# A change to a kernel

A Trainium2 kernel in raw Bass. Each change is traced through the code before it is run; then its result is given, and at the end why.

## The inputs

From the reference program:

~~~python
D_MODEL = 1024
BATCH = 1
SEQ = 1024
DEPTH = 2
GRID_W = 64
CTX_LEN = 256
N_HEADS = 8
N_KV_HEADS = 2
HEAD_DIM = 64
GROUP = N_HEADS // N_KV_HEADS
ATTN_W = N_HEADS * HEAD_DIM
KV_W = N_KV_HEADS * HEAD_DIM
SHORT_W = 512
SHORT_K = 3
CONF_W = 512
CONF_K = 31
N_BRANCH = 3
Q_BLOCK = 128
ROPE_THETA = 10000.0
RMS_EPS = 1e-6
LN_EPS = 1e-5
SPLIT_SIZES = (ATTN_W, KV_W, KV_W, ATTN_W,
               SHORT_W, SHORT_W, SHORT_W, SHORT_W,
               CONF_W, CONF_W, CONF_W,
               N_BRANCH * D_MODEL)
D_IN = sum(SPLIT_SIZES)
K_LO = ATTN_W
V_HI = ATTN_W + 2 * KV_W
kernel_name = "hybrid_gqa_shortconv_conformer_dit_block"
_drawn_inputs = setup_inputs
def setup_inputs(seed: int = 0) -> dict:
    key = jax.random.key(seed)
    ks = jax.random.split(key, 24)
    f32 = jnp.float32
    beta = (8.0 * DEPTH) ** -0.25
    def nrm(k, shape, scale):
        return jax.random.normal(k, shape, f32) * scale
    return {
        "x": nrm(ks[0], (BATCH, SEQ, D_MODEL), 1.0),
        "c": nrm(ks[1], (BATCH, D_MODEL), 1.0),
        "ctx": nrm(ks[2], (BATCH, CTX_LEN, D_MODEL), 1.0),
        "c_ctx": nrm(ks[3], (D_MODEL,), 1.0),
        "w_mod": nrm(ks[4], (DEPTH, D_MODEL, 3 * D_MODEL), D_MODEL ** -0.5),
        "b_mod": nrm(ks[5], (DEPTH, 3 * D_MODEL), 0.02),
        "w_in": nrm(ks[6], (DEPTH, D_MODEL, D_IN), D_MODEL ** -0.5),
        "q_gain": 1.0 + nrm(ks[7], (DEPTH, HEAD_DIM), 0.02),
        "k_gain": 1.0 + nrm(ks[8], (DEPTH, HEAD_DIM), 0.02),
        "w_proj_attn": nrm(ks[9], (DEPTH, ATTN_W, D_MODEL), beta * ATTN_W ** -0.5),
        "w_short_conv": nrm(ks[10], (DEPTH, SHORT_K, SHORT_W), SHORT_K ** -0.5),
        "w_proj_short": nrm(ks[11], (DEPTH, SHORT_W, D_MODEL), beta * SHORT_W ** -0.5),
        "w_conf_dw": nrm(ks[12], (DEPTH, CONF_K, CONF_W), CONF_K ** -0.5),
        "b_conf_dw": nrm(ks[13], (DEPTH, CONF_W), 0.02),
        "conf_ln_g": 1.0 + nrm(ks[14], (DEPTH, CONF_W), 0.02),
        "conf_ln_b": nrm(ks[15], (DEPTH, CONF_W), 0.02),
        "w_proj_conf": nrm(ks[16], (DEPTH, CONF_W, D_MODEL), beta * CONF_W ** -0.5),
        "b_proj_conf": nrm(ks[17], (DEPTH, D_MODEL), 0.02),
        "w_out": nrm(ks[18], (DEPTH, D_MODEL, D_MODEL), beta * D_MODEL ** -0.5),
        "post_ln_g": 1.0 + nrm(ks[19], (DEPTH, D_MODEL), 0.02),
        "post_ln_b": nrm(ks[20], (DEPTH, D_MODEL), 0.02),
    }
def setup_inputs(seed=0):
    import zlib
    import numpy as np
    out = dict(_drawn_inputs(seed))
    spreads = {}
    factors = {'ctx': 8.0,
     'c_ctx': 6.027,
     'b_mod': 6.147,
     'q_gain': 8.0,
     'k_gain': 8.0,
     'b_conf_dw': 8.0,
     'conf_ln_g': 58.661,
     'conf_ln_b': 53.441,
     'b_proj_conf': 35.364}
    for name, (base, spread) in spreads.items():
        noise = np.random.default_rng([zlib.crc32(name.encode()), seed]).standard_normal(out[name].shape)
        drawn = base * np.exp(spread * noise) if base else spread * noise
        out[name] = __import__('jax').numpy.asarray(drawn.astype(out[name].dtype))
    for name, factor in factors.items():
        out[name] = (out[name] * factor).astype(out[name].dtype)
    return out
~~~

## The kernel

This version passes the check below. Parts that the changes do not touch are left out, as marked.

~~~python
from contextlib import ExitStack
import numpy as np
import concourse.bass as bass
from concourse import mybir
F32 = mybir.dt.float32
F32R = mybir.dt.float32r
ACT = mybir.ActivationFunctionType
ALU = mybir.AluOpType
AX_X = mybir.AxisListType.X
P = 128
D = 1024
KD = D // P
LAT, CTX = 1024, 256
TALL = LAT + CTX
NTOK = TALL // P
DEPTH = 2
GRID_W = 64
HD = 64
NKV = 2
W3 = 512
KW = W3 // P
SHORT_K, CONF_K = 3, 31
NB = 4
BW = D // NB
SPAD, CPAD = SHORT_K // 2, CONF_K // 2
ALPHA = (2.0 * DEPTH) ** 0.25
LN_EPS, RMS_EPS = 1e-5, 1e-6
HCW = CPAD + LAT + CPAD + CTX + CPAD + 1
EW = 1296
B5 = TALL * 4
TL = [TALL] + [LAT] * (DEPTH - 1)
_Q, _K, _V, _ZA = range(0, 4), [4], [5], range(6, 10)
_SB, _SC, _SH, _ZS = range(10, 14), range(14, 18), range(18, 22), range(22, 26)
_CA, _CG, _ZC = range(26, 30), range(30, 34), range(34, 38)
_GA, _GB, _GC = range(38, 46), range(46, 54), range(54, 62)
W_ORDER = [*_K, *_Q, *_V, *_GB, *_GA, *_GC, *_ZA]
for _i in range(KW):
    W_ORDER += [_CG[_i], _CA[_i]]
for _i in range(KW):
    W_ORDER += [_SC[_i], _SH[_i], _ZS[_i], _SB[_i]]
# ... lines 41 to 47 stand in the diff
GRP = 512
V_PG, V_PB, V_BPC, V_CG, V_CB, V_BDW = 0, 8, 16, 24, 28, 32
V_WS = 36
V_WC = V_WS + KW * SHORT_K
V_BM = V_WC + KW * CONF_K
NV = V_BM + 3 * KD
O_K, O_Q0, O_KT, O_Q1, O_Q2, O_Q3, O_V = range(7)
QKV_OPS = (O_K, O_Q0, O_Q1, O_Q2, O_Q3, O_V)
O_CMEAN, O_CVAR, N_OPS = 7, 8, 13
O_OMEAN, O_OVAR = (9, 11), (10, 12)
SLOT = (0, 1536)
TB = (3072, 3584)
FB = (0, 512)
PT0 = (1024, 3072)
S0 = 1536
O0 = 3584
TAPS = [t for t in range(CONF_K) if t != CPAD]
N_TAP = KW * len(TAPS)
TAPS_CONF, TAPS_SH, TAPS_SB = 12, 8, 10
def chunks(n):
    return [(c, min(512, n - c)) for c in range(0, n, 512)]
def segs(T):
    return [(0, LAT, 0)] + ([(LAT, CTX, 1)] if T > LAT else [])
def op_width(l, op):
    return TALL if l == 0 or op in (O_K, O_V, O_KT) else LAT
def group(l, g):
    return (0, GRP) if g == 0 else (GRP, TL[l] - GRP)
def halves(l):
    w = group(l, 1)[1]
    return [(0, w // 2), (w // 2, w // 2)]
def half_bank(l, h, f):
    return TB[f % 2] if h == 0 else SLOT[(J0[l] + I_OUT + 2 * KD - 2) % 2]
def op_cols(l, op):
    for g in range(2):
        if op in (O_OMEAN[g], O_OVAR[g]):
            c0, w = group(l, g)
            return [(c0 + c, m) for c, m in chunks(w)]
    return chunks(op_width(l, op))
def pieces(l, op):
    n = sum(len(op_cols(a, b)) for a in range(DEPTH) for b in range(N_OPS) if (a, b) < (l, op))
    return [(n + i, c, m) for i, (c, m) in enumerate(op_cols(l, op))]
def last_piece(l, op):
    return pieces(l, op)[-1][0]
def qkv_width(l, i):
    return TALL if i in (0, 5) else TL[l]
def wide(i):
    return W3 if I_M <= i < I_OUT else D
def tile_of(n):
    l = 0 if n < NJ else 1
    return l, n - J0[l]
def is_kept(n):
    l, i = tile_of(n)
    return l == DEPTH - 1 and i >= I_OUT + KD
def filled(l):
    return N_FILL[l] > N_G
def is_gate(n):
    l, i = tile_of(n)
# ... lines 105 to 111 stand in the diff
def chunk_base(l):
    return sum(len(gate_chunks(a)) for a in range(l)) + (N_PRE if l > 0 else 0)
def chunks_until(n):
    l, i = tile_of(n)
    if i < 0:
        return chunk_base(l) + i + 1
    return chunk_base(l) + sum(g <= i - I_G for g, _, _ in gate_chunks(l))
def att_units(l):
    u = [(t, g, 0, NTOK) for t in range(LAT // P) for g in range(NKV)]
    if TL[l] > LAT:
        u += [(t, g, LAT // P, CTX // P) for t in range(LAT // P, NTOK) for g in range(NKV)]
    return u
def unit_base(l):
    return sum(len(att_units(a)) for a in range(l))
def step_base(l):
    return sum(u[3] for a in range(l) for u in att_units(a))
def q_next(l, un, kt):
    U = att_units(l)
    long, to_short = U[un][3] > 2, un + 1 < len(U) and U[un + 1][3] == 2
    if long and kt == 8:
        v = un + 2
    elif kt == (9 if long else 1) and to_short:
        v = un + 3
    else:
        return None
    return v if v < len(U) else None
def heads_at(nk, kt):
    if nk == 2:
        return (0, 1, 2, 3) if kt == 0 else ()
    return (kt // 2,) if kt % 2 == 0 and kt < 8 else ()
def exps_at(nk, kt):
    if nk == 2:
        return (0, 1, 2, 3) if kt == 0 else ()
    return (kt // 2,) if kt % 2 == 0 and kt < 8 else ()
def score_at(h, nk):
    return S0 + (256 * h if nk == 2 else 0)
def with_bank(l, un, h):
    return h | 1 if un > 0 and att_units(l)[un - 1][3] == 2 else h
def steps_of(l):
    return [(un, kt) for un, u in enumerate(att_units(l)) for kt in range(u[3])]
def norms_at(nk, kt):
    if nk == 2:
        return (0, 1, 2, 3) if kt == 1 else ()
    return {3: (0,), 5: (1,), 7: (2,), 8: (3,)}.get(kt, ())
def q_place(l, un):
    if un < 2:
        return PT0[un]
    return S0 + (1024 if att_units(l)[un - 2][3] == 2 else 0)
def pt_table():
    out, n = {}, [0, 0]
    for l in range(DEPTH):
        for un, kt in steps_of(l):
            out[l, un, kt] = (kt % 2, n[kt % 2])
# ... lines 165 to 171 stand in the diff
    for un, kt in steps_of(l):
        points.append(((un, kt), SLICE_LAT[l][kt] if att_units(l)[un][3] > 2 else SLICE_CTX[kt]))
    points.append((("e", 0), 24))
    cols = [m for _, _, m in gate_chunks(l) for _ in range(24)]
    out, at, used, want = {}, 0, 0, 0
    for key, n in points:
        want += 512 * n
        first = at
        while used + cols[at] <= want:
            used += cols[at]
            at += 1
        out[key] = (first, at)
    out["e", 1] = (at, len(cols))
    return out
FILL = [fill_table(l) for l in range(DEPTH)]
def done_chunks(l, key):
    a, b = FILL[l][key]
    return range(a // 24, b // 24)
def done_tiles(l, key):
    ch = gate_chunks(l)
    return [ch[c][0] for c in done_chunks(l, key) if c + 1 == len(ch) or ch[c + 1][0] != ch[c][0]]
class Steps:
    def __init__(self, eng, sem):
        self.eng, self.sem, self.n = eng, sem, 0
    def done(self, ins):
        ins.then_inc(self.sem, 1)
        self.n += 1
        self.eng.wait_ge(self.sem, self.n)
def build(nc, hT_in, cvec, wmod0, wmod, w8, w4, vecs, gains, rope, ident_in, outT):
    with ExitStack() as ctx:
        def sem(name):
            return ctx.enter_context(nc.semaphore(name))
        base = [(nc.sbuf_base + 31) // 32 * 32]
        def region(nbytes):
            at = base[0]
            base[0] = at + (nbytes + 31) // 32 * 32
            return at
        def at(name, shape, dt, offset):
            return nc.alloc_sbuf_tensor_at(name, shape, dt, offset=offset)
        rU = region(2 * KD * B5)
        rY = region(2 * KW * B5)
        rW = region(6 * D * 4)
        rX = region(41984)
        rE = region(6 * EW * 4)
        rC = region(0)
        HALF = KD * B5
        Uh = at("Uh", [P, KD, TALL], F32R, rU)
        Ul = at("Ul", [P, KD, TALL], F32R, rU + HALF)
        ACC = [at(f"ACC{l}", [P, KD, t], F32, rU) for l, t in enumerate(TL)]
        Mh = [at(f"Mh{l}", [P, KD, t], F32R, rU) for l, t in enumerate(TL)]
        YAh = [at(f"YAh{l}", [P, KW, t], F32R, rU + HALF) for l, t in enumerate(TL)]
        YAl = [at(f"YAl{l}", [P, KW, t], F32R, rU + HALF + KW * t * 4) for l, t in enumerate(TL)]
        Ml = [at(f"Ml{l}", [P, KD, t], F32R, rU + HALF) for l, t in enumerate(TL)]
        wmA = [at(f"wmA{i}", [P, KD, BW], F32, o) for i, o in enumerate(
            (rU + 4 * B5, rU + 4 * B5 + 8192, rU + HALF + 4 * B5, rU + HALF + 4 * B5 + 8192,
             rX + 2 * B5, rX + 2 * B5 + 8192, rX + 2 * B5 + 16384, rE + 2 * EW * 4))]
        hL = [at(f"hL{i}", [P, TALL], F32, rY + i * B5) for i in range(KD)]
        fc = [at(f"fc{i}", [P, TALL], F32, rY + i * B5) for i in range(2)]
        sq = at("sq", [P, TALL], F32, rY + 2 * B5)
        qn = at("qn", [P, TALL], F32, rY + 3 * B5)
        qa = at("qa", [P, TALL], F32, rY + 4 * B5)
        qb = at("qb", [P, TALL], F32, rY + 5 * B5)
        raw = [at(f"raw{i}", [P, TALL], F32, rY + (6 + i) * B5) for i in range(2)]
        Pr = at("Pr", [P, 2, 4, TALL], F32, rY)
        Yh = at("Yh", [P, KW, TALL], F32R, rY)
        Yl = at("Yl", [P, KW, TALL], F32R, rY + KW * B5)
        stgP = [at(f"stgP{i}", [P, GRP], F32, rY + 4 * B5 + i * 2048) for i in range(N_PRE)]
        wmB = [at(f"wmB{i}", [P, D], F32, rY + i * 4096) for i in range(KD)]
        qo = at("qo", [P, NTOK, W3], F32, rX)
        cosT = [at("cosT0", [P, TALL], F32, rX), at("cosT1", [P, TALL], F32, rE + 2 * EW * 4)]
        sinT = [at("sinT0", [P, TALL], F32, rX + B5), at("sinT1", [P, TALL], F32, rE + 3 * EW * 4)]
        kT = at("kT", [P, NKV, TALL], F32R, rX + 20480)
        Vt = at("Vt", [P, NTOK, NKV, P], F32R, rX + 30720)
        hc = at("hc", [P, KW, HCW], F32, rX)
# ... lines 246 to 297 left out
        graw = nc.dram_tensor("graw", [max(N_FILL), P, TALL], F32, kind="Internal").ap()
# ... lines 299 to 366 left out
        s_o = sem("o_written")
        s_zl = [sem(f"z_attn_landed{i}") for i in range(2)]
        s_zs = sem("z_attn_silu")
        s_yaf = sem("y_attn_float")
        s_yast = [sem(f"y_attn_stored{i}") for i in range(2)]
        s_yal = [sem(f"y_attn_landed{i}") for i in range(2)]
        s_yah = sem("y_attn_hi")
        s_ya = sem("y_attn_ready")
        s_ybf = sem("y_short_float")
        s_ybh = sem("y_short_hi")
        s_yb = sem("y_short_ready")
        s_ycf = sem("y_conf_float")
        s_ych = sem("y_conf_hi")
        s_yc = sem("y_conf_ready")
        s_pad = sem("pads_zeroed")
        s_conv = sem("conv_tile_done")
        s_mgf = sem("merged_float")
        s_mgh = sem("merged_hi")
        s_mg = sem("merged_split")
        s_lacc = sem("ln_square_added")
        s_csum = sem("ln_sum")
        s_dev = sem("ln_deviation")
        s_lsq = sem("ln_square")
        s_std = sem("ln_std")
        s_norm = sem("ln_normalised")
        s_hact = sem("conf_activated")
        s_z = sem("z_ready")
        s_hn = sem("h_normalised")
        s_hst = sem("h_stored")
        s_outst = sem("out_stored")
        c_dve = sem("c_dve")
        block = ctx.enter_context(nc.Block())
        def wait_job(eng, n):
            eng.wait_ge(mm[n % 2], jobs_of(n))
        def wait_piece(eng, f):
            eng.wait_ge(t_free[f % 2], f // 2 + 1)
        def wait_slot(eng, n):
            eng.wait_ge(sfree[n % 2], jobs_of(n))
        @block.sync
        def _(sp):
            def load(n):
                l, i = tile_of(n)
                w = wide(i)
                if w == W3:
                    src = w4[l, i - I_M]
                elif i < 0:
                    src = w8[l, I_G + N_G + i]
                else:
                    src = w8[l, i if i < I_M else N_WIN + (i - I_OUT) % KD]
                if n >= 2:
                    sp.wait_ge(wsplit[n % 2], n // 2 * 2)
                sp.dma_start(wraw[n % 2][:, :w], src).then_inc(wland[n % 2], 16)
            for b in range(NB):
                for part in range(2):
                    sp.dma_start(wmA[2 * b + part][:], wmod0[b, part]).then_inc(s_wm[2 * b + part], 16)
                sp.dma_start(hL[2 * b][:], hT_in[2 * b]).then_inc(s_hin[2 * b], 16)
                if b == 0:
                    load(0)
                    load(1)
                sp.dma_start(hL[2 * b + 1][:], hT_in[2 * b + 1]).then_inc(s_hin[2 * b + 1], 16)
            sp.dma_start(cosT[0][:], rope[0]).then_inc(s_rope, 16)
            sp.dma_start(sinT[0][:], rope[1]).then_inc(s_rope, 16)
            sp.dma_start(gain[:], gains[0]).then_inc(s_gain, 16)
            for l in range(DEPTH):
                j0 = J0[l]
                T = TL[l]
                ahead = 2 if filled(l) else 0
                for i in range(2, I_CONF + ahead):
                    load(j0 + i)
                    if l > 0 and i == 2:
                        for t, d in enumerate((0, 1, 4, 5)):
                            sp.wait_ge(s_norm, 20 * l)
                            sp.dma_start(e[d][:, :TALL], tabs[t]).then_inc(s_tabl, 16)
                def load_mod(turn, ks):
                    if turn > 0:
                        sp.wait_ge(s_wmu, KD * turn)
# ... lines 443 to 449 stand in the diff
                        for p in range(2):
                            sp.wait_ge(s_gst[p], 8 * (chunk_base(l) - N_PRE * l + len(gate_chunks(l))))
                    sp.dma_start(e[4 + i % 2][:, :T], graw[N_G + i][:, :T]).then_inc(s_zl[i % 2], 16)
                if filled(l):
# ... lines 454 to 460 stand in the diff
                    sp.dma_start(yAd[i][:, :T], e[2 + i % 2][:, :T]).then_inc(s_yast[i % 2], 16)
                    if filled(l) and i + 2 < KW:
                        load_za(i + 2)
                if l + 1 < DEPTH:
                    for p in range(2):
                        sp.wait_ge(s_yast[p], 8 * KW * (l + 1))
                    sp.wait_ge(s_tab, 4)
# ... lines 468 to 474 stand in the diff
                def load_gate(q):
                    if q < 2:
                        sp.wait_ge(s_yb, KW * (l + 1))
                    else:
                        sp.wait_ge(s_gp, N_G * l + q - 1)
                    sp.dma_start(e[2 + q % 2][:, :T], graw[q][:, :T]).then_inc(s_gl[q % 2], 16)
                def load_ya(i):
                    if i < 2:
                        sp.wait_ge(s_lacc, 20 * l + KW)
                        for p in range(2):
                            sp.wait_ge(s_yast[p], 8 * KW * (l + 1))
                    else:
                        sp.wait_ge(s_ya, KW * l + i - 1)
                    sp.dma_start(e[i % 2][:, :T], yAd[i][:, :T]).then_inc(s_yal[i % 2], 16)
                for q in range(N_G):
                    load(j0 + I_M + q)
                    if q == 1:
                        load_gate(0)
                        load_gate(1)
                    elif q > 1:
                        load_gate(q)
                    if q == 3:
                        load_ya(0)
                        load_ya(1)
                    if q in (5, 6):
                        load_ya(q - 3)
                src = hT_in if l == 0 else hT1
                if l > 0:
                    sp.wait_ge(s_hst, 16 * 2 * KD)
                for g in range(2):
                    c0, w = group(l, g)
                    for j in range(KD):
                        for n in ([0, 1] if g == j == 0 else [g * KD + j + 1]):
                            if n < 2 * KD and not is_kept(j0 + I_OUT + n):
                                load(j0 + I_OUT + n)
                        if j >= 2:
                            sp.wait_ge(s_z, KD * (2 * l + g) + j - 1)
                        elif g == 0:
                            sp.wait_ge(s_gp, N_G * (l + 1) - 1 + j)
                        sp.dma_start(e[2 + j % 2][:, c0:c0 + w], src[j][:, c0:c0 + w]).then_inc(s_hin[j], 16)
                if l + 1 < DEPTH:
                    for n in range(j0 + NJ, J0[l + 1] + 2):
                        load(n)
            c0, w = group(DEPTH - 1, 0)
            for j in range(KD):
                sp.wait_ge(s_hn, KD * 2 * (DEPTH - 1) + j + 1)
                sp.dma_start(outT[j][:, c0:c0 + w], Z[0][:, j, :w]).then_inc(s_outst, 16)
            c0, w = group(DEPTH - 1, 1)
            for h, (x, m) in enumerate(halves(DEPTH - 1)):
                for j in range(KD):
                    sp.wait_ge(s_hn, KD * (2 * (DEPTH - 1) + 1 + h) + j + 1)
                    sp.dma_start(outT[j][:, c0 + x:c0 + x + m], Z[1][:, j, x:x + m]).then_inc(s_outst, 16)
            sp.wait_ge(s_outst, 16 * 3 * KD)
        @block.gpsimd
        def _(pool):
            latest = [0]
            def split_half(n, a):
                hi, lo = split_of(n)
                w, par, nh = wide(tile_of(n)[1]), n % 2, n // 2
                if n < 2:
                    pool.wait_ge(wland[par], 16)
                s = slice(a * w // 2, (a + 1) * w // 2)
                nc.gpsimd.tensor_copy(hi[:, s], wraw[par][:, s]).then_inc(whi[par], 1)
                pool.wait_ge(whi[par], nh * 2 + (a + 1))
                nc.gpsimd.tensor_tensor(lo[:, s], wraw[par][:, s],
                                        hi[:, s].bitcast(F32), ALU.subtract).then_inc(wsplit[par], 1)
            def split(n):
                latest[0] = n
                l, i = tile_of(n)
                par, nh = n % 2, n // 2
                pool.wait_ge(wland[par], nh * 16 + 16)
                if l == DEPTH - 1 and i >= I_OUT:
                    wait_job(pool, J0[l] + (I_M if i < I_OUT + 2 else I_OUT) - 1)
# ... lines 548 to 569 left out
            for l in range(DEPTH):
# ... lines 571 to 597 left out
                units = att_units(l)
# ... lines 599 to 604 left out
                def refill(key):
                    for g in done_tiles(l, key):
                        split(j0 + I_G + g + 2)
# ... lines 608 to 629 left out
                for n in range(I_G + N_FILL[l] + 2, I_CONF + 2):
# ... lines 631 to 636 left out
                for n in range(I_CONF + 2, I_CONF + 6):
                    split(j0 + n)
                    if l + 1 < DEPTH:
                        t = n - I_CONF - 2
# ... lines 641 to 645 left out
                for n in range(j0 + I_CONF + 6, J0[l + 1] + 2 if l + 1 < DEPTH else j0 + I_OUT + KD):
                    split(n)
        @block.tensor
        def _(pe):
# ... lines 650 to 771 left out
            for l in range(DEPTH):
# ... lines 773 to 829 left out
                def gate_slice(key):
                    for pos in range(*FILL[l][key]):
                        g, c, m = gate_chunks(l)[pos // 24]
                        gate_matmul(j0 + I_G + g, xb + pos // 24, pos % 24, c, m)
                units = att_units(l)
# ... lines 835 to 872 left out
                def pv(step):
# ... lines 874 to 878 left out
                    if kt == 0 and ub + un > 0:
                        pe.wait_ge(s_o, ub + un)
# ... lines 881 to 933 left out
                pe.wait_ge(s_o, ub + len(units))
                pe.wait_ge(f_free, xb + len(gate_chunks(l)))
                for i in range(I_G + N_FILL[l], I_CONF + 1):
                    job(j0 + i, T, Uh, Ul)
                for i in range(I_CONF + 1, I_ZC):
                    turn, half = divmod(i - I_CONF - 1, 2)
# ... lines 940 to 959 left out
                for q in range(N_G):
# ... lines 961 to 969 left out
                    job(j0 + I_M + q, T, *((YAh[l], YAl[l]) if q // 8 == 1 else (Yh, Yl)), before)
# ... lines 971 to 1002 left out
                if nxt:
                    wait_slot(pe, j0 + NJ - 2)
# ... lines 1005 to 1034 left out
        def _(act):
# ... lines 1036 to 1056 left out
            for l in range(DEPTH):
# ... lines 1058 to 1107 left out
                if l > 0:
                    act.wait_ge(s_hst, 16 * 2 * KD)
                k_hi()
                evac(3)
                square(O_Q1)
                evac(4)
                square(O_Q2)
                square(O_Q3)
                evac(5)
                gate_out(("a", 0))
                gate_out(("a", 1))
                v_hi((0, 1))
                units = att_units(l)
                ub, sb = unit_base(l), step_base(l)
                def q_hi(un):
                    at = q_place(l, un)
                    act.wait_ge(s_qt, ub + un + 1)
                    for b in range(2):
                        ins = fn(qT[un % 2][0:HD, 0].rearrange("p (a b q) -> p a b q", a=2, b=2)[:, :, b],
                                 PS[b * HD:(b + 1) * HD, at:at + 256].rearrange("p (a q) -> p a q", a=2),
                                 ACT.Copy, scale=HD ** -0.5)
                    ins.then_inc(s_qhi, 1)
                def exps(un, h):
                    g, nk = un % 2, units[un][3]
                    s0 = score_at(h, nk)
                    m = 4 * g + h
                    act.wait_ge(s_nm, 4 * (ub + un) + with_bank(l, un, h) + 1)
                    fn(Pr[:, g, h, :nk * P], PS[:, s0:s0 + nk * P], ACT.Exp, bias=nm[:, m:m + 1],
                       accum_out=rs[:, g, h:h + 1]).then_inc(s_exp, 1)
                def o_copy(un):
                    act.wait_ge(s_pv, ub + un + 1)
                    fn(ob[HD:P], PS[HD:P, O0:O0 + 512], ACT.Copy).then_inc(s_oc, 1)
                q_hi(0)
                gate_out(("a", 2))
                v_hi((2,))
                gate_out(("a", 3))
                act.wait_ge(s_q, 4 * (l + 1))
                act.wait_ge(s_kv, 2 * (l + 1))
                for h in range(4):
                    exps(0, h)
                    if h == 3:
                        q_hi(1)
                    gate_out(("p", h))
                before = []
                for step, (un, kt) in enumerate(steps_of(l)):
                    nk = units[un][3]
                    bank, n = PT[l, un, kt]
                    v = q_next(l, un, kt)
                    if kt % 2 == 0:
                        for key in before:
                            gate_out(key)
                        before = []
                        if nk > 2 and v is not None:
                            q_hi(v)
                        if un > 0 and kt == 0:
                            o_copy(un - 1)
                    act.wait_ge(pt_done[bank], n + 1)
                    fn(PTh[(sb + step) % 3][:], PS[:, PT0[bank]:PT0[bank] + 512], ACT.Copy).then_inc(pt_hi[bank], 1)
                    if nk > 2 and v is not None and kt % 2 == 1:
                        q_hi(v)
                    if un + 1 < len(units):
                        for h in exps_at(nk, kt):
                            exps(un + 1, h)
                    before.append((un, kt))
                    if nk == 2 and kt == 1:
                        for key in before:
                            gate_out(key)
                        before = []
                        if v is not None:
                            q_hi(v)
                o_copy(len(units) - 1)
                for key in before:
                    gate_out(key)
                gate_out(("e", 0))
                gate_out(("e", 1))
                for i in range(KW):
                    if filled(l):
                        act.wait_ge(s_zl[i % 2], 16 * (i // 2 + 1))
                        fn(e[4 + i % 2][:, :T], e[4 + i % 2][:, :T], ACT.Silu).then_inc(s_zs, 1)
                        continue
                    wait_job(act, j0 + I_ZA + i)
                    if i >= 2:
                        act.wait_ge(s_yaf, KW * l + i - 1)
                    fn(e[4 + i % 2][:, :T], slot(i % 2, T), ACT.Silu).then_inc(sfree[i % 2], 1)
                for p in range(2):
                    act.wait_ge(s_gst[p], 8 * (xb - N_PRE * l + len(gate_chunks(l))))
                def store_table(t):
                    act.wait_ge(s_tab, 4 + t + 1)
                    act.dma_start(tabs[t], e[4 + t % 2][:, :TALL]).then_inc(s_tabst[t % 2], 16)
                for i in range(KW):
                    n = j0 + I_CONF + 2 * i
                    wait_job(act, n)
                    if i > 0 or not filled(l):
                        wait_slot(act, n - 1)
                    fn(e[0][:, :T], slot(0, T), ACT.Sigmoid).then_inc(sfree[0], 1)
                    if l + 1 < DEPTH:
                        for t in ((0,), (1, 2), (3,), ())[i]:
                            store_table(t)
                if l + 1 < DEPTH:
                    for p in range(2):
                        act.wait_ge(s_tabst[p], 32)
                for i in range(KW):
                    n = j0 + I_SHORT + 4 * i
                    wait_job(act, n)
                    wait_slot(act, n - 1)
                    fn(e[0][:, :T], slot(0, T), ACT.Copy).then_inc(sfree[0], 1)
                    wait_job(act, n + 2)
                    if i > 0:
                        act.wait_ge(s_ybf, KW * l + i)
                    fn(e[4][:, :T], slot(0, T), ACT.Silu).then_inc(sfree[0], 1)
                    act.wait_ge(s_ybf, KW * l + i + 1)
                    fn(Yh[:, i, :T], e[3][:, :T], ACT.Copy).then_inc(s_ybh, 1)
                def silu_z(i):
                    n = j0 + I_ZC + i
                    wait_job(act, n)
                    act.wait_ge(s_conv, KW * l + i + 1)
                    fn(hc[:, i, :T], slot(i % 2, T), ACT.Silu).then_inc(sfree[i % 2], 1)
                def squares(first, srcs):
                    for n, s in enumerate(srcs):
                        act.wait_ge(s_dev, first + n + 1)
                        if n >= 2:
                            act.wait_ge(s_lacc, first + n - 1)
                        fn(e[n % 2][:, :T], s, ACT.Square).then_inc(s_lsq, 1)
                def mean(op, nt):
                    copy_pieces(op, e[4], float(KD) / nt)
                    act.sem_inc(s_mean, 1)
                def root(op, nt):
                    for f, c, n in pieces(l, op):
                        act.wait_ge(t_done, f + 1)
                        fn(e[4][:, c:c + n], tbank(f, n), ACT.Sqrt, scale=float(KD) / nt,
                           bias=eps[:]).then_inc(t_free[f % 2], 1)
                    wait_piece(act, f)
                    act.sem_inc(s_std, 1)
                silu_z(0)
                silu_z(1)
                silu_z(2)
                mean(O_CMEAN, KW)
                squares(20 * l, [cv[:, i, :T] for i in range(KW)])
                silu_z(3)
                def attn_hi(i):
                    act.wait_ge(s_yal[i % 2], 16 * (2 * l + i // 2 + 1))
                    fn(YAh[l][:, i, :T], e[i % 2][:, :T], ACT.Copy).then_inc(s_yah, 1)
                def conf_act(i):
                    act.wait_ge(s_norm, 20 * l + i + 1)
                    fn(cv[:, i, :T], cv[:, i, :T], ACT.Silu, scale=vec[:, l, V_CG + i:V_CG + i + 1],
                       bias=vec[:, l, V_CB + i:V_CB + i + 1]).then_inc(s_hact, 1)
                def conf_hi(i):
                    wait_job(act, j0 + I_M + 7)
                    act.wait_ge(s_ycf, KW * l + i + 1)
                    fn(Yh[:, i, :T], cv[:, i, :T], ACT.Copy).then_inc(s_ych, 1)
                def merged_hi(j):
                    act.wait_ge(s_mgf, KD * l + j + 1)
                    fn(Mh[l][:, j, :T], e[4 + j % 2][:, :T], ACT.Copy).then_inc(s_mgh, 1)
                wait_job(act, j0 + I_ZC + 3)
                for q in range(N_G):
                    act.wait_ge(s_gl[q % 2], 16 * (N_G // 2 * l + q // 2 + 1))
# ... lines 1264 to 1320 left out
                def early_gate(i):
# ... lines 1322 to 1325 left out
                    act.dma_start(graw[N_G - N_PRE + i][:, :GRP], stgP[i][:]).then_inc(s_pst, 16)
# ... lines 1327 to 1403 left out
        def _(dve):
# ... lines 1405 to 1458 left out
            for l in range(DEPTH):
# ... lines 1460 to 1518 left out
                mean_square(3, T)
                mean_square(4, T)
                normed(3, T, e[4], e[5], q_out(2))
                normed(4, T, e[4], e[5], q_out(3))
                v_lo((0, 1))
                units = att_units(l)
                ub, sb = unit_base(l), step_base(l)
                def q_lo(un):
                    at = q_place(l, un)
                    dve.wait_ge(s_qhi, ub + un + 1)
                    hi, lo = (qT[un % 2][0:HD, a].rearrange("p (a b q) -> p a b q", a=2, b=2) for a in range(2))
                    for b in range(2):
                        ins = stt(lo[:, :, b], PS[b * HD:(b + 1) * HD, at:at + 256].rearrange(
                            "p (a q) -> p a q", a=2), HD ** -0.5, hi[:, :, b].bitcast(F32), ALU.mult, ALU.subtract)
                    ins.then_inc(s_qlo, 1)
                def maxes(un, h):
                    g, nk = un % 2, units[un][3]
                    s0 = score_at(h, nk)
                    m = 4 * g + h
                    dve.wait_ge(s_s, 4 * (ub + un) + with_bank(l, un, h) + 1)
                    nc.vector.reduce_max(nm[:, m:m + 1], PS[:, s0:s0 + nk * P], AX_X, negate=True).then_inc(s_nm, 1)
                def norm(un, h):
                    x, nk = 4 * (ub + un) + h, units[un][3]
                    p, r = Pr[:, un % 2, h, :nk * P], ri[:, un % 2, h:h + 1]
                    dve.wait_ge(s_exp, x + 1)
                    if x >= 8:
                        dve.wait_ge(s_pn, x - 7)
                    st.done(nc.vector.reciprocal(r, rs[:, un % 2, h:h + 1]))
                    ts(p, p, r, None, ALU.mult).then_inc(s_pn, 1)
                def o_out(un):
                    t, g, _, _ = units[un]
                    dve.wait_ge(s_oc, ub + un + 1)
                    dst = qo[:, t, g * 4 * HD:(g + 1) * 4 * HD].rearrange("p (a q) -> p a q", q=P)
                    hi, lo = (x.rearrange("p (a b q) -> p a b q", a=2, b=2)
                              for x in (PS[0:HD, O0:O0 + 512], ob[HD:P]))
                    for b in range(2):
                        ins = tt(dst[b * HD:(b + 1) * HD], hi[:, :, b], lo[:, :, b], ALU.add)
                    ins.then_inc(s_o, 1)
                q_lo(0)
                v_lo((2,))
                dve.sem_inc(s_kv, 1)
                for h in range(4):
                    maxes(0, h)
                    if h > 0:
                        norm(0, h - 1)
                q_lo(1)
                norm(0, 3)
                for step, (un, kt) in enumerate(steps_of(l)):
                    nk = units[un][3]
                    b = (sb + step) % 3
                    bank, n = PT[l, un, kt]
                    v = q_next(l, un, kt)
                    early = kt % 2 == 0
                    if early and nk > 2 and v is not None:
                        q_lo(v)
                    if un + 1 < len(units):
                        for h in heads_at(nk, kt):
                            maxes(un + 1, h)
                    if early and un > 0 and kt == 0:
                        o_out(un - 1)
                    dve.wait_ge(pt_hi[bank], n + 1)
                    tt(PTl[b][:], PS[:, PT0[bank]:PT0[bank] + 512], PTh[b][:].bitcast(F32),
                       ALU.subtract).then_inc(pt_free[bank], 1)
                    if nk > 2 and v is not None and not early:
                        q_lo(v)
                    if un + 1 < len(units):
                        for h in norms_at(nk, kt):
                            norm(un + 1, h)
                    if nk == 2 and v is not None:
                        q_lo(v)
                o_out(len(units) - 1)
                dve.wait_ge(s_o, ub + len(units))
                for i in range(KW):
                    if i >= 2:
                        dve.wait_ge(s_yast[i % 2], 16 * (2 * l + 1))
                    if filled(l):
                        dve.wait_ge(s_zs, i + 1)
                    else:
                        wait_slot(dve, j0 + I_ZA + i)
                    tt(e[2 + i % 2][:, :T].rearrange("p (t c) -> p t c", c=P), qo[:, :T // P, i * P:(i + 1) * P],
                       e[4 + i % 2][:, :T].rearrange("p (t c) -> p t c", c=P), ALU.mult).then_inc(s_yaf, 1)
                tap_at = [0]
                def conv_taps(count):
                    for s in range(tap_at[0], tap_at[0] + count):
                        i, tap = s // len(TAPS), TAPS[s % len(TAPS)]
                        wt = V_WC + i * CONF_K + tap
                        for c0, n, who in segs(T):
                            ins = stt(cv[:, i, c0:c0 + n], hc[:, i, CPAD * who + c0 + tap:CPAD * who + c0 + tap + n],
                                      vec[:, l, wt:wt + 1], cv[:, i, c0:c0 + n], ALU.mult, ALU.add)
                        st.done(ins)
                        if s % len(TAPS) == len(TAPS) - 1:
                            dve.sem_inc(s_conv, 1)
                    tap_at[0] += count
                if l == 0:
                    mod_row(modrow, TB[1], 0)
                dve.wait_ge(s_pad, sum(len(segs(t)) + 1 for t in TL[:l + 1]))
                for i in range(KW):
                    n = j0 + I_CONF + 2 * i + 1
                    wait_job(dve, n)
                    wait_slot(dve, n - 1)
                    for c0, m, who in segs(T):
                        ins = tt(hc[:, i, CPAD * (1 + who) + c0:CPAD * (1 + who) + c0 + m],
                                 PS[:, SLOT[1] + c0:SLOT[1] + c0 + m], e[0][:, c0:c0 + m], ALU.mult)
                    st.done(ins)
                    dve.sem_inc(sfree[1], 1)
                    wt = V_WC + i * CONF_K + CPAD
                    for c0, m, who in segs(T):
                        ins = ts(cv[:, i, c0:c0 + m], hc[:, i, CPAD * (1 + who) + c0:CPAD * (1 + who) + c0 + m],
                                 vec[:, l, wt:wt + 1], vec[:, l, V_BDW + i:V_BDW + i + 1], ALU.mult, ALU.add)
                    st.done(ins)
                    if l == 0:
                        mod_col(i)
                    conv_taps(TAPS_CONF - 4)
                    if l == 0 and i < 3:
                        mod_row(modrow, TB[1], i + 1)
                    conv_taps(4)
                if l + 1 < DEPTH:
                    dve.wait_ge(s_tab, 8)
                wait_slot(dve, j0 + I_SHORT - 1)
                st.done(nc.vector.memset(e[1][:], 0.0))
                for i in range(KW):
                    n = j0 + I_SHORT + 4 * i
                    wait_job(dve, n + 1)
                    wait_slot(dve, n)
                    for c0, m, who in segs(T):
                        ins = tt(e[1][:, SPAD * (1 + who) + c0:SPAD * (1 + who) + c0 + m],
                                 PS[:, SLOT[1] + c0:SLOT[1] + c0 + m], e[0][:, c0:c0 + m], ALU.mult)
                    st.done(ins)
                    dve.sem_inc(sfree[1], 1)
                    for tap in range(SHORT_K):
                        wt = vec[:, l, V_WS + i * SHORT_K + tap:V_WS + i * SHORT_K + tap + 1]
                        for c0, m, who in segs(T):
                            x = e[1][:, SPAD * who + c0 + tap:SPAD * who + c0 + tap + m]
                            if tap == 0:
                                ins = ts(e[2][:, c0:c0 + m], x, wt, None, ALU.mult)
                            else:
                                ins = stt(e[2][:, c0:c0 + m], x, wt, e[2][:, c0:c0 + m], ALU.mult, ALU.add)
                        st.done(ins)
                    conv_taps(TAPS_SH)
                    wait_job(dve, n + 3)
                    st.done(tt(e[2][:, :T], slot(1, T), e[2][:, :T], ALU.mult))
                    dve.sem_inc(sfree[1], 1)
                    wait_slot(dve, n + 2)
                    tt(e[3][:, :T], e[2][:, :T], e[4][:, :T], ALU.mult).then_inc(s_ybf, 1)
                    conv_taps(TAPS_SB)
                    dve.wait_ge(s_ybh, KW * l + i + 1)
                    tt(Yl[:, i, :T], e[3][:, :T], Yh[:, i, :T].bitcast(F32), ALU.subtract).then_inc(s_yb, 1)
                def inverse_std(k, c0, w):
                    dve.wait_ge(s_std, k + 1)
                    st.done(nc.vector.reciprocal(e[4][:, c0:c0 + w], e[4][:, c0:c0 + w]))
                def add_square(j, first, c0, w):
                    dve.wait_ge(s_lsq, first + j + 1)
                    total, x = e[5][:, c0:c0 + w], e[j % 2][:, c0:c0 + w]
# ... lines 1672 to 1703 left out
                for q in range(N_G):
                    branch, j = divmod(q, KD)
                    n = j0 + I_M + q
                    wait_job(dve, n)
                    dve.wait_ge(s_sg, N_G * l + q + 1)
# ... lines 1709 to 1890 left out
~~~

## The check

Each version is built for the chip and then run in the instruction-level simulator with its race detector on. The run must end, and the outputs must be finite and agree with the reference within bounds. A version can fail by a data race, a semaphore race, a deadlock, NaN or inf, wrong values, a read of memory that it has not written, or a refusal by the build. The simulator fills memory that was never written with NaN and refuses most reads of bytes that still belong to an earlier tile.

## Change 1, to the kernel above

~~~diff
--- before.py
+++ after.py
@@ -41,7 +41,7 @@
 W_ORDER += [*_ZC]
 N_WIN = len(W_ORDER)
 N_G = 24
-N_FILL = [N_G, N_G + 4]
+N_FILL = [N_G + 4, N_G + 4]
 I_QKV, I_G, I_ZA, I_CONF, I_SHORT, I_ZC, I_M, I_OUT, NJ = 0, 6, 30, 34, 42, 58, 62, 86, 102
 N_PRE = 8
 J0 = [0, NJ + N_PRE]
@@ -105,7 +105,7 @@
     return i < 0 or I_G <= i < I_G + N_FILL[l]
 def jobs_of(n):
     l, i = tile_of(n)
-    return l * ((NJ - N_G) // 2) + (i - (N_FILL[l] if i >= I_G + N_FILL[l] else 0)) // 2 + 1
+    return sum((NJ - N_FILL[a]) // 2 for a in range(l)) + (i - (N_FILL[l] if i >= I_G + N_FILL[l] else 0)) // 2 + 1
 def gate_chunks(l):
     return [(g, c, m) for g in range(N_FILL[l]) for c, m in chunks(TL[l])
             if l == 0 or not N_G - N_PRE <= g < N_G or c >= GRP]
@@ -165,7 +165,7 @@
             n[kt % 2] += 1
     return out
 PT = pt_table()
-SLICE_LAT = {0: (4, 9, 4, 7, 4, 7, 4, 9, 9, 9), 1: (3, 8, 3, 7, 3, 7, 3, 7, 8, 7)}
+SLICE_LAT = {0: (5, 11, 5, 9, 5, 9, 5, 10, 11, 10), 1: (3, 8, 3, 7, 3, 7, 3, 7, 8, 7)}
 SLICE_CTX = (12, 22)
 def fill_table(l):
     points = [(("a", i), n) for i, n in enumerate((32, 32, 12, 20))] + [(("p", i), 24) for i in range(4)]
@@ -443,7 +443,7 @@
                     for k in ks:
                         sp.dma_start(wmB[k][:], wmod[turn, k]).then_inc(s_wmb, 16)
                 if l == 0:
-                    wait_job(sp, I_ZA)
+                    sp.wait_ge(s_o, len(att_units(l)))
                 def load_za(i):
                     if i < 2:
                         sp.wait_ge(s_o, unit_base(l) + len(att_units(l)))
@@ -454,7 +454,8 @@
                     load_za(0)
                     load_za(1)
                 for i in range(KW):
-                    load(j0 + I_CONF + ahead + i)
+                    if ahead + i < KW or l > 0:
+                        load(j0 + I_CONF + ahead + i)
                     if l == 0:
                         load_mod(0, range(2 * i, 2 * i + 2))
                     sp.wait_ge(s_yaf, KW * l + i + 1)
@@ -468,7 +469,7 @@
                     sp.dma_start(cosT[1][:], rope[0]).then_inc(s_rope, 16)
                     sp.dma_start(sinT[1][:], rope[1]).then_inc(s_rope, 16)
                     sp.dma_start(gain[:], gains[l + 1]).then_inc(s_gain, 16)
-                for i in range(I_CONF + KW + ahead, I_M):
+                for i in range(I_CONF + KW + (ahead if l > 0 else 0), I_M):
                     if l == 0 and i in (I_CONF + 4, I_CONF + 6, I_CONF + 8):
                         load_mod((i - I_CONF) // 2 - 1, range(KD))
                     load(j0 + i)
~~~

### Trace

1. The hunks, in order.
 - `N_FILL = [N_G + 4, N_G + 4]`: layer 0 goes from 24 to 28 filled tiles, so `filled(0)` turns true. The z_a tiles 30..33 become filler, with rows 24..27 of `graw`.
 - `jobs_of`: the layer-1 offset becomes `(102-28)//2 = 37` per parity (it was 39).
 - `SLICE_LAT[0]`: the per-step filler amounts rise from a sum of 66 to 80.
 - SP: `wait_job(sp, I_ZA)` becomes `sp.wait_ge(s_o, len(att_units(l)))`.
 - SP: the loads inside the z_a loop become conditional for layer 0.
 - SP: the start expression of the remaining-load loop changes for layer 0.
 - Through `filled(0)`, layer 0 now uses `load_za`, `s_zl` and `s_zs`, loading into `e[4]`, `e[5]`.

2. Job counts. Layer 0 no longer runs 30..33 as slot jobs. For i=34, `jobs_of` gives (34-28)//2+1 = 4. Tiles 0, 2 and 4 are the three earlier even jobs, so the fourth is 34, which agrees. Layer 1, i=0 gives 37+0+1 = 38. Layer 0 has 102-28 = 74 slot jobs, 37 per parity, and J0[1]=110 is even, so parity holds. The counts are consistent.

3. Filler table, layer 0. Total work is 28·24·1280 = 860160 columns, 1680 units of 512. The points ask for 96 ("a") + 96 ("p") + 16·80 = 1280 + 4·34 = 136 + 24 ("e",0) = 1632. Since 1632 < 1680, `cols[at]` never runs off its end, and ("e",1) takes the last 48 units. The table is well formed.

4. Could the larger slices stall PE on `f_free`? A 256-wide chunk is worth 12 units and the largest latent slice is 11, so no chunk both begins and ends inside one latent slice. The PE order of slices against transposes is left out (lines 835 to 933), so whether a stall can close a cycle cannot be decided on the page, and nothing printed shows one.

5. Weight loads on SP, layer 0, `ahead`=2. The first loop loads 2..35. In the z_a loop, i=0 loads 36 and i=1 loads 37; for i=2 and 3, `ahead + i < KW` is false. The last loop starts at 38 and runs to 61. Each tile is loaded exactly once. Layer 1 loads 36..39 and then starts at 34+4+2 = 40. `load_mod(1, ...)` still comes at i=38, directly before load 38, the same place relative to tiles as earlier. Every tile of these loops has one load.

6. Splits on Pool. `refill` splits `j0 + I_G + g + 2`; for g=27 this is tile 35. The loop `range(I_G + N_FILL[l] + 2, I_CONF + 2)` is range(36, 36), empty, and the next loop begins at 36. Loads 34 and 35 need the splits of 32 and 33, which follow gate tiles 24 and 25. These do not depend on anything SP issues after load 35. No cycle appears there.

7. `load_mod(0)` writes `wmB` over `rY`, which holds `Pr` during attention. The new wait is `s_o` at 20, which is 16 latent units plus 4 context units. `o_out(un)` comes after `s_oc`, which follows `s_pv` of that unit, so the last unit's use of `Pr` is finished. This replaces the old wait soundly.

8. `load_za` in layer 0. For i<2 it waits for `s_o` and for `s_gst[p]` at 8·(0-0+84) = 672, which is 42 stores of 16 on each parity for the 84 chunks. Rows 24..27 of `graw` have then landed. For i=2 and 3, the call follows `sp.wait_ge(s_yaf, KW * l + i + 1)`, so DVE has read `e[4+i%2]` before it is overwritten. ScalarE waits for `s_zl[i % 2]` at 16, 16, 32, 32; DVE waits for `s_zs` at 1..4. Starting from zero, all of these are right in layer 0. At the end of layer 0 both `s_zl` stand at 32 and `s_zs` stands at 4.

9. Do those waits carry the layer? ScalarE has `act.wait_ge(s_zl[i % 2], 16 * (i // 2 + 1))`, and DVE has `dve.wait_ge(s_zs, i + 1)`. Neither has a term in `l`, and the diff touches neither. Neighbouring waits do, such as `s_yaf, KW * l + i - 1`. In the passing kernel only layer 1 was filled, so starting at zero was right for its single use. Now layer 1 is a second use.

10. Layer 1 by hand.
 - i=0: SP reaches `load_za(0)` and waits for `s_gst[p]` at 8·(92-8+48) = 1056, so every gate store of layer 1 must land before the DMA into `e[4]` is issued.
 - ScalarE finishes `gate_out(("e", 1))` and waits for `s_zl[0]` at 16. It already holds 32, so the wait passes at once.
 - ScalarE then runs Silu in place on `e[4][:, :1024]`, reading and writing it, while SP's DMA into the same bytes is not issued or is in flight. Nothing printed orders the two.
 - i=1 does the same with `e[5]`.
 - i=2 needs 32 on `s_zl[0]`, also already met, so ScalarE runs Silu on `e[4]` again.

11. DVE in layer 1 has the same hole: `s_zs` is already 4, so waits for 1..4 all pass. Its multiply reads `e[4]` and `e[5]` unordered with both ScalarE's Silu and the z DMA. Its own later wait on `s_yast` is for the stores from `e[2]` and `e[3]`, and comes only at i=2 and 3.

12. Could another wait close it? ScalarE's wait on `s_gst` stands after the z_a loop. Even if it came earlier, it would order only the stores, not the load from `graw` that follows them. The Trainium skill's DMA page says data has landed only once the full completion increment has arrived; the increment meant here is a third 16 on `s_zl[0]` (to 48), which no one waits for. No semaphore clear is printed.

13. Weighing. Layer 0 holds in the printed lines: loads, splits, job counts and z_a waits agree. The possible stall of step 4 is unseen. The race in layer 1 on `e[4]` and `e[5]` holds on every schedule, because the waits are met before the accesses they should guard. Values would come out wrong as well, but the race detector should meet the unordered DMA write and the Silu and multiply accesses first. The forecast is a data race in layer 1.

Verdict before the run: it fails with a data race (chance of passing: 4 in 100).

### Result

The version read memory that it had not written, or went out of bounds.

~~~text
RuntimeError: Attempt to read data for sbuf tensor e4_119 (id: 76) accessed memory that's potentially conflicting with
  - PTh1_128 (line 210, 
~~~

## Trying a fix

Steps 9 to 11 found it. The message's `e4_119` is the `e[4]` that step 10's unguarded Silu reads, and `PTh1_128` is likely the attention tile still holding those bytes; its remainder is cut. Both waits need a layer term: `s_zl` 48 and 64, `s_zs` 5 to 8.

~~~diff
--- before.py
+++ after.py
@@ -1184,5 +1184,5 @@
                 for i in range(KW):
                     if filled(l):
-                        act.wait_ge(s_zl[i % 2], 16 * (i // 2 + 1))
+                        act.wait_ge(s_zl[i % 2], 16 * (KW // 2 * l + i // 2 + 1))
                         fn(e[4 + i % 2][:, :T], e[4 + i % 2][:, :T], ACT.Silu).then_inc(s_zs, 1)
                         continue
@@ -1594,5 +1594,5 @@
                         dve.wait_ge(s_yast[i % 2], 16 * (2 * l + 1))
                     if filled(l):
-                        dve.wait_ge(s_zs, i + 1)
+                        dve.wait_ge(s_zs, KW * l + i + 1)
                     else:
                         wait_slot(dve, j0 + I_ZA + i)
~~~

Each parity of `s_zl` gains 32 per layer and `s_zs` gains 4, so the layer-1 waits become 48, 48, 64, 64 and 5 to 8, all reachable, while the layer-0 values stay as they were. Silu then follows its own DMA and the multiply follows its own Silu. The remaining risk is a later fault in layer 1 that this read hid, or one in left-out lines that assume layer 0 is not filled. The printed counts agree, so passing is likely. Chance of passing: 82 in 100.

The patched version passed the check.

The run confirms that the two layer terms together clear the refused read and that no further fault shows in the simulator; the patched version was not run on a chip. It cures the fault, and the change gives up nothing. The first try calls the read "the `e[4]` that step 10's unguarded Silu reads", but the message names no reader, and DVE's multiply reads that tile too. Neither hunk was tested alone.

## Why change 1 failed

The rule that decides the case: the simulator refuses most reads of bytes that still belong to an earlier tile, as "The check" says. Before the change `N_FILL = [N_G, N_G + 4]` left layer 0 unfilled, so layer 1 was the only use of both semaphores and counting from zero was right.

A chip would be harmed: by the code nothing holds the readers until the load lands, and the Trainium skill's DMA page counts data as landed only at the full increment.

The trace in hindsight. Steps 9 to 11 found the fault and its arithmetic; step 13 went wrong with "the race detector should meet the unordered DMA write and the Silu and multiply accesses first". It assumed that a later DMA write would be paired with the early read, and never asked what `e[4]` held when that read came. The declaration of `PTh` is not printed, so the overlap itself was not shown, but the question of ownership was open on the page.

Step 10 also followed ScalarE first. DVE's printed path from `o_out(len(units) - 1)` to its multiply has only `s_o` and the already met `s_zs` for i=0, while ScalarE must first finish `gate_out(("e", 1))`, so DVE likely reads earlier.

The stall left open in step 4 did not show in the patched version's run. The counts of steps 2, 3, 8 and 10 (37, 1680 against 1632, 672, 1056) recount correctly.

To carry over. When a change makes a path run in a second layer, recheck each semaphore wait on that path for a layer term. If one is missing, ask what the guarded bytes hold at the early read, since a buffer shared with another tile can give a refused read rather than a race report.
